# A change to a kernel

A Trainium2 kernel in Tile. Each change is traced through the code before it is run; then its result is given, and at the end why.

## The inputs

From the reference program:

~~~python
D_MODEL = 1024
BATCH = 1
SEQ = 2048
DEPTH = 1
CHUNK = 64
D_SSM = D_MODEL // 2
SSM_GROUP = 16
N_SSM_GROUPS = D_SSM // SSM_GROUP
SSM_STATE = 64
D_RWKV = D_MODEL // 2
RWKV_HEAD = 64
N_RWKV_HEADS = D_RWKV // RWKV_HEAD
DECAY_LORA = 64
AAA_LORA = 64
GATE_LORA = 128
D_RWKV_IN = 3 * D_RWKV + GATE_LORA + DECAY_LORA + AAA_LORA
D_IN = D_SSM + D_RWKV_IN + 2 * D_MODEL
D_FF = 4 * D_MODEL
RMS_EPS = 1e-6
GN_EPS = 64e-5
L2_EPS = 1e-12
MIN_NEG_REAL = -1e-4
kernel_name = "hybrid_s5_rwkv7_gated_block"
_first_inputs = setup_inputs
_narrow_inputs = setup_inputs
~~~

The reference program's inputs, by name, type and shape:

~~~text
x: float32 [1, 2048, 1024]
norm1_g: float32 [1, 1024]
w_in: float32 [1, 1024, 4352]
lam_re: float32 [1, 32, 64]
lam_im: float32 [1, 32, 64]
log_dt: float32 [1, 32]
b_re: float32 [1, 32, 64, 16]
b_im: float32 [1, 32, 64, 16]
c_re: float32 [1, 32, 16, 64]
c_im: float32 [1, 32, 16, 64]
d_skip: float32 [1, 512]
w_glu: float32 [1, 512, 512]
b_glu: float32 [1, 512]
mu_rwkv: float32 [1, 1792]
w0: float32 [1, 512]
w2: float32 [1, 64, 512]
a0: float32 [1, 512]
a2: float32 [1, 64, 512]
g2: float32 [1, 128, 512]
k_k: float32 [1, 512]
k_a: float32 [1, 512]
r_k: float32 [1, 8, 64]
lnx_g: float32 [1, 512]
lnx_b: float32 [1, 512]
w_branch: float32 [1, 1024, 1024]
w_out: float32 [1, 1024, 1024]
norm2_g: float32 [1, 1024]
w_ff1: float32 [1, 1024, 4096]
w_ff2: float32 [1, 4096, 1024]
norm_f_g: float32 [1024]
~~~

## The kernel

This version passes the check below. Parts that the changes do not touch are left out, as marked.

~~~python
import math
from contextlib import ExitStack
import numpy as np
import concourse.bass as bass
import concourse.tile as tile
from concourse import mybir
from concourse._compat import with_exitstack
F32 = mybir.dt.float32
F32R = mybir.dt.float32r
U32 = mybir.dt.uint32
I32 = mybir.dt.int32
ACTF = mybir.ActivationFunctionType
ALU = mybir.AluOpType
PSUM = bass.MemoryType.PSUM
DRAM = bass.MemoryType.DRAM
S = 2048
DM = 1024
NK = DM // 128
WT = 512
NW = S // WT
KAPPA = math.exp(-0.5)
VEC = ["norm1_g", "mu_rwkv", "norm2_g", "b_glu", "w0", "a0", "k_k", "k_a", "r_k", "lnx_g", "lnx_b"]
VEC_N = {"norm1_g": 8, "mu_rwkv": 14, "norm2_g": 8}
VOFF = {}
# ... lines 25 to 28 left out
NVEC = _o
CST = [("ident", 128), ("r7", 16), ("bo", 128), ("bo64", 128), ("cent", 128), ("msi", 128),
       ("lvl", 320), ("i64", 64), ("rst", 512)]
COFF = {}
# ... lines 33 to 36 left out
NCST = _o
NCST_A = 144
def shape_constants():
    c = np.zeros((128, NCST), np.float32)
    def put(n, a):
        o, w = COFF[n]
        c[:, o:o + w] = a
# ... lines 44 to 58 left out
    put("rst", np.tile((np.arange(128) % 64 != 0).astype(np.float32), 4)[None, :])
    return np.concatenate([c, lv[0].astype(np.float32)], 1)
NCST_T = NCST + 64
def weave(main, *others, ratio=1):
    others = [g for g in others if g is not None]
    for _ in main:
        for _ in range(ratio):
            for g in list(others):
                if next(g, StopIteration) is StopIteration:
                    others.remove(g)
    for g in others:
        for _ in g:
            pass
def robin(*gens):
    gens = [g for g in gens if g is not None]
    live = [g for g in gens if not getattr(g, "side", False)]
    while live:
        for g in list(gens):
            if next(g, StopIteration) is StopIteration:
                gens.remove(g)
                if g in live:
                    live.remove(g)
class Side:
    side = True
    def __init__(self, g):
        self.g = g
    def __next__(self):
        return next(self.g)
    def __iter__(self):
        return self
class Late:
    def __init__(self, n=1):
        self.q, self.n = [], n
    def put(self, f):
        self.q.append(f)
        while len(self.q) > self.n:
            self.q.pop(0)()
    def flush(self):
        while self.q:
            self.q.pop(0)()
def mm3(nc, ps, wh, wl, xh, xl, start, stop):
    nc.tensor.matmul(ps, wh, xl, start=start, stop=False)
    nc.tensor.matmul(ps, wl, xh, start=False, stop=False)
    nc.tensor.matmul(ps, wh, xh, start=False, stop=stop)
class Net:
    pass
def split_const(x, n):
    parts = []
    for i in range(n):
        if i < n - 1:
            m, e = math.frexp(x)
            p = math.ldexp(round(m * 512), e - 9)
        else:
            p = x
        parts.append(p)
        x -= p
    return parts
def rms_scale(nc, pool, K, xt, name, sq):
    ss = pool.tile([128, 1], F32, tag="ss", name=f"ss{name}")
    nc.scalar.activation(sq, xt, ACTF.Square, accum_out=ss)
    rs = pool.tile([128, 1], F32, tag="rs", name=f"rs{name}")
    nc.gpsimd.tensor_scalar(rs, ss, 1.0 / DM, 1e-6, op0=ALU.mult, op1=ALU.add)
    rq = pool.tile([128, 1], F32, tag="rq", name=f"rq{name}")
    nc.gpsimd.tensor_tensor(rq, rs, K.mhalf, op=ALU.pow)
    return rq
def s5_stream(tc, nc, K, io, u_d, z_d, pool, ps):
    NP = 2
    st = pool.tile([128, 32], F32, name="lam")
    nc.sync.dma_start(st, io["lam"])
    ldt = pool.tile([128, 16], F32, name="ldt")
    for e in range(2):
        nc.sync.dma_start(ldt[64 * e:64 * e + 64, :], io["ldt"][e:e + 1, :].partition_broadcast(64))
    bc = pool.tile([128, 4, 16, 16], F32, name="bc")
    nc.sync.dma_start(bc, io["bc"])
    dsk = pool.tile([128, 512], F32, name="dsk")
    nc.sync.dma_start(dsk, io["dsk"].partition_broadcast(128))
    yield
    def t16(n):
        return pool.tile([128, 16], F32, name=n)
    V = nc.vector
# ... lines 139 to 141 left out
    MAGIC = 12582912.0
    en, er, ep, ex = t16("en"), t16("er"), t16("ep"), t16("ex")
    ei = [pool.tile([128, 16], I32, name=f"ei{i}") for i in range(2)]
# ... lines 145 to 148 left out
        V.tensor_scalar(en, en, MAGIC, None, op0=ALU.add)
        V.tensor_scalar(en, en, MAGIC, None, op0=ALU.subtract)
# ... lines 151 to 156 left out
        V.tensor_scalar(ep, ep, 1.0, None, op0=ALU.add)
        V.tensor_scalar(ex, en, -126.0, 127.0, op0=ALU.max, op1=ALU.min)
        V.tensor_tensor(en, en, ex, op=ALU.subtract)
# ... lines 160 to 167 left out
    V.tensor_tensor(al, lr, dt, op=ALU.mult)
    V.tensor_tensor(th, li, dt, op=ALU.mult)
    exp16(mag, al)
    kq, r0 = t16("kq"), t16("r0")
    V.tensor_scalar(kq, th, 1.0 / (2.0 * math.pi), None, op0=ALU.mult)
    V.tensor_scalar(kq, kq, MAGIC, None, op0=ALU.add)
    V.tensor_scalar(kq, kq, MAGIC, None, op0=ALU.subtract)
# ... lines 175 to 185 left out
    PW = pool.tile([128, 2, 9, 16], F32, name="PW")
    PR = pool.tile([128, 2, 9, 16], F32, name="PR")
    A8 = pool.tile([128, 2, 16, 16], F32, name="A8")
    NI = pool.tile([128, 2, 16, 16], F32, name="NI")
# ... lines 190 to 194 left out
    def cmul(orr, oi, ar, ai, br, bi):
        V.tensor_tensor(c1, ai, bi, op=ALU.mult)
        V.tensor_tensor(c2, ai, br, op=ALU.mult)
        V.tensor_tensor(orr, ar, br, op=ALU.mult)
        V.tensor_tensor(oi, ar, bi, op=ALU.mult)
        V.tensor_tensor(orr, orr, c1, op=ALU.subtract)
        V.tensor_tensor(oi, oi, c2, op=ALU.add)
# ... lines 202 to 213 left out
    V.tensor_tensor(den, lr, lr, op=ALU.mult)
    V.tensor_tensor(c1, li, li, op=ALU.mult)
    V.tensor_tensor(den, den, c1, op=ALU.add)
    V.reciprocal(den, den)
    V.tensor_scalar(xm1, PW[:, 0, 1, :], 1.0, None, op0=ALU.subtract)
    V.tensor_tensor(c1, xm1, lr, op=ALU.mult)
    V.tensor_tensor(c2, PW[:, 1, 1, :], li, op=ALU.mult)
    V.tensor_tensor(c1, c1, c2, op=ALU.add)
    V.tensor_tensor(qr, c1, den, op=ALU.mult)
    V.tensor_tensor(c1, PW[:, 1, 1, :], lr, op=ALU.mult)
    V.tensor_tensor(c2, xm1, li, op=ALU.mult)
    V.tensor_tensor(c1, c1, c2, op=ALU.subtract)
    V.tensor_tensor(qi, c1, den, op=ALU.mult)
    bb = pool.tile([128, 2, 16, 16], F32, name="bb")
    t256 = pool.tile([128, 16, 16], F32, tag="tg", name="t256")
# ... lines 229 to 236 left out
    CB = pool.tile([128, 2, NP, 2, 16], F32, name="CB")
    FB = pool.tile([128, 2, NP, 2, 8, 16], F32, name="FB")
    X = pool.tile([128, 2, NP, 257], F32, name="X")
    TZ = pool.tile([128, 8, 2 * NP, 16], F32, name="TZ")
# ... lines 241 to 245 left out
    def s5ps(n):
        return ps.tile([128, 512], F32, tag="s5", name=n)
    def prev_x(c0):
        return X[:, :, :, c0:c0 + 128]
    for q in range(16 // NP):
# ... lines 251 to 253 left out
        ut = pool.tile([128, 2, 8, fw], F32, tag="ut", name=f"ut{q}")
        for hf in range(2):
            nc.sync.dma_start(ut[:, hf], u_d.rearrange("(h c t) f -> h c t f", h=2, t=8)[hf, :, :, f0:f0 + fw])
        G = pool.tile([128, 2, NP, 8, 16], F32, tag="G", name=f"G{q}")
        tg = pool.tile([128, NP, 8, 16], F32, tag="tg", name=f"tg{q}")
        shp = [128, NP, 8, 16]
        def pw(a, i, lo):
            return a[:, i, lo:lo + 8, p0:p0 + NP].rearrange("p t g -> p g t").unsqueeze(3).to_broadcast(shp)
        def mb(a, i):
            return a[:, i, p0:p0 + NP, :].unsqueeze(2).to_broadcast(shp)
        V.tensor_tensor(G[:, 0], pw(PR, 0, 1), mb(bb, 0), op=ALU.mult)
        V.tensor_tensor(tg, pw(PR, 1, 1), mb(bb, 1), op=ALU.mult)
        V.tensor_tensor(G[:, 0], G[:, 0], tg, op=ALU.subtract)
        V.tensor_tensor(G[:, 1], pw(PR, 0, 1), mb(bb, 1), op=ALU.mult)
        V.tensor_tensor(tg, pw(PR, 1, 1), mb(bb, 0), op=ALU.mult)
# ... lines 269 to 273 left out
        F0 = pool.tile([128, 2, NP, 8, 16], F32, tag="F0", name=f"F0{q}")
        V.tensor_tensor(F0[:, 0], pw(PW, 0, 1), mb(bc, 2), op=ALU.mult)
        V.tensor_tensor(tg, pw(PW, 1, 1), mb(bc, 3), op=ALU.mult)
        V.tensor_tensor(F0[:, 0], F0[:, 0], tg, op=ALU.subtract)
        V.tensor_tensor(F0[:, 1], pw(PW, 1, 1), mb(bc, 2), op=ALU.mult)
        V.tensor_tensor(tg, pw(PW, 0, 1), mb(bc, 3), op=ALU.mult)
# ... lines 280 to 292 left out
        E = pool.tile([128, 2, NP, 128], F32, tag="E", name=f"E{q}")
# ... lines 294 to 299 left out
        KK = pool.tile([128, 2 * NP, 16], F32, tag="KK", name=f"KK{q}")
# ... lines 301 to 306 left out
        ug = pool.tile([128, 2, 2 * NP, 8, 16], F32, tag="ug", name=f"ug{q}")
# ... lines 308 to 310 left out
        uT = pool.tile([128, 2 * NP, 256], F32, tag="uT", name=f"uT{q}")
        for half in range(NP):
# ... lines 313 to 328 left out
        XB = X[:, :, :, 1:257].rearrange("p r g (b i) -> p r g b i", i=16)
        m1 = pool.tile([128, 2, NP, 16], F32, tag="m1", name=f"m1{q}")
        m2 = pool.tile([128, 2, NP, 16], F32, tag="m2", name=f"m2{q}")
        def cof(a, ri, k, n):
            return a[:, ri, k, p0:p0 + NP].unsqueeze(2).to_broadcast([128, NP, n])
        def caxpy(dst, src, k, n, d1, d2):
            for ri in range(2):
                V.tensor_tensor(d1[:, ri, :, 0:n], src[ri], cof(A8, 0, k, n), op=ALU.mult)
                V.tensor_tensor(d2[:, ri, :, 0:n], src[1 - ri], cof(NI, ri, k, n), op=ALU.mult)
            V.tensor_tensor(d1[:, :, :, 0:n], d1[:, :, :, 0:n], d2[:, :, :, 0:n], op=ALU.add)
            V.tensor_tensor(dst, dst, d1[:, :, :, 0:n], op=ALU.add)
# ... lines 340 to 347 left out
        f1 = pool.tile([128, 15, 15], F32, tag="f1", name=f"f1{q}")
        f2 = pool.tile([128, 15, 15], F32, tag="f2", name=f"f2{q}")
        for g in range(NP):
            for ri in range(2):
                def pwb(a, r):
                    return a[:, r, 0:15, p0 + g].unsqueeze(1).to_broadcast([128, 15, 15])
                def car(r):
                    return XB[:, r, g, 0:15, 15:16].to_broadcast([128, 15, 15])
# ... lines 356 to 361 left out
        zt = pool.tile([128, 2, 8, fw], F32, tag="ut", name=f"zt{q}")
# ... lines 363 to 378 left out
def phase_a(tc, nc, K, io, u_d, pm_d, h_d, z_d):
    with ExitStack() as st:
        hpool = st.enter_context(tc.tile_pool(name="a_h", bufs=1))
        psm = st.enter_context(tc.tile_pool(name="a_psm", bufs=4, space=PSUM))
        pss = st.enter_context(tc.tile_pool(name="a_pss", bufs=4, space=PSUM))
        HH = [hpool.tile([128, NK, S // 2], F32R, name=f"hh{i}") for i in range(2)]
        HL = [hpool.tile([128, NK, S // 2], F32R, name=f"hl{i}") for i in range(2)]
        g1 = K.vec("norm1_g")
        with ExitStack() as s2:
            np_ = s2.enter_context(tc.tile_pool(name="a_n", bufs=2))
            wuh = np_.tile([128, 4, NK, 128], F32R, name="wuh", bufs=1)
            wul = np_.tile([128, 4, NK, 128], F32R, name="wul", bufs=1)
            def norm_window(w):
                xn = []
                for i in range(4):
                    t = 4 * w + i
                    xt = np_.tile([128, DM], F32, tag="xt", name=f"xt{t}")
                    nc.sync.dma_start(xt, io["x"][128 * t:128 * t + 128, :])
                    xs = np_.tile([128, DM], F32, tag="xn", name=f"xn{t}", bufs=5)
# ... lines 398 to 402 left out
                for k in range(NK):
                    pt = pss.tile([128, 512], F32, tag="s5", name=f"pt{w}_{k}")
# ... lines 405 to 414 left out
            def do_spill():
                while spill:
                    w = spill.pop(0)
                    o = 512 * (w % 2)
                    nc.sync.dma_start(h_d[0, w], HH[w // 2][:, :, o:o + 512].bitcast(F32))
                    nc.sync.dma_start(h_d[1, w], HL[w // 2][:, :, o:o + 512].bitcast(F32))
            def u_half(h):
                late = Late()
                for t in range(8):
                    pu = psm.tile([128, 512], F32, tag="mm", name=f"u{h}_{t}")
# ... lines 425 to 433 left out
                    us = np_.tile([128, 512], F32, tag="us", name=f"us{h}_{t}")
# ... lines 435 to 439 left out
            def wu_load():
                for m in range(4):
                    wr = np_.tile([128, NK, 128], F32, tag="wur", name=f"wur{m}")
                    nc.sync.dma_start(wr, io["win"][m])
                    nc.vector.tensor_copy(wuh[:, m], wr)
                    nc.gpsimd.tensor_tensor(wul[:, m], wr, wuh[:, m], op=ALU.subtract)
                    yield
            weave(norm_window(0))
            weave(norm_window(1), wu_load())
            def rest():
                yield from norm_window(2)
                yield from norm_window(3)
# ... lines 452 to 454 left out
        wp = st.enter_context(tc.tile_pool(name="a_w", bufs=2))
        sp = st.enter_context(tc.tile_pool(name="a_s5", bufs=1))
        mu = K.vec("mu_rwkv")
        om = wp.tile([128, 14], F32, name="om", bufs=1)
        nc.vector.tensor_scalar(om, mu, -1.0, 1.0, op0=ALU.mult, op1=ALU.add)
        def load(m):
            wr = wp.tile([128, NK, 128], F32, tag="wr", name=f"wr{m}")
            nc.sync.dma_start(wr, io["win"][m])
            wh = wp.tile([128, NK, 128], F32R, tag="wh", name=f"wh{m}")
            wl = wp.tile([128, NK, 128], F32R, tag="wl", name=f"wl{m}")
            nc.scalar.copy(wh, wr)
            nc.gpsimd.tensor_tensor(wl, wr, wh, op=ALU.subtract)
            return wh, wl
        def dense():
            nxt = load(4)
            late = Late()
            for m in range(4, 18):
# ... lines 472 to 476 left out
                for w in range(NW):
                    pp = psm.tile([128, 512], F32, tag="mm", name=f"p{m}_{w}")
# ... lines 479 to 484 left out
                    sg = wp.tile([128, 512], F32, tag="sg", name=f"sg{m}_{w}", bufs=3)
# ... lines 486 to 491 left out
                    if w < NW - 1:
                        last = wp.tile([128, 1], F32, tag="lc", name=f"lc{m}_{w}")
# ... lines 494 to 499 left out
def phase_b(tc, nc, K, io, pm_d, ob_d, h_d, gt_d):
    V, A, P, T = nc.vector, nc.scalar, nc.gpsimd, nc.tensor
    NS = S // 128
    with ExitStack() as st:
        cp = st.enter_context(tc.tile_pool(name="b_c", bufs=1))
        ep = st.enter_context(tc.tile_pool(name="b_e", bufs=1))
        xp = st.enter_context(tc.tile_pool(name="b_x", bufs=3))
        ip = st.enter_context(tc.tile_pool(name="b_i", bufs=1))
        gw = st.enter_context(tc.tile_pool(name="b_w", bufs=1))
        psd = st.enter_context(tc.tile_pool(name="b_pd", bufs=2, space=PSUM))
        psg = st.enter_context(tc.tile_pool(name="b_pg", bufs=2, space=PSUM))
        psi = st.enter_context(tc.tile_pool(name="b_pi", bufs=2, space=PSUM))
        psc = st.enter_context(tc.tile_pool(name="b_pc", bufs=1, space=PSUM))
        psy = st.enter_context(tc.tile_pool(name="b_py", bufs=1, space=PSUM))
        ct = cp.tile([128, NCST_T], F32, name="cstb")
        nc.sync.dma_start(ct, io["cst"])
        def cst(n):
            o, w = COFF[n]
            return ct[:, o:o + w]
# ... lines 519 to 525 left out
        lora = cp.tile([128, 512], F32, name="lora")
        nc.sync.dma_start(lora, io["lora"])
        g2 = cp.tile([128, 512], F32, name="g2")
# ... lines 529 to 531 left out
        ika = cp.tile([128, 4], F32, name="ika")
        V.tensor_scalar(ika, k_a, -1.0, 1.0, op0=ALU.mult, op1=ALU.add)
        geps = cp.tile([128, 1], F32, name="geps")
        P.memset(geps, 64e-5)
        cmid = cp.tile([128, 4, 2 * NS + 1], F32, name="cmid")
        eend = cp.tile([128, 4, 2 * NS + 1], F32, name="eend")
        gam = cp.tile([128, 4, 2 * NS + 1], F32, name="gam")
        P.memset(eend, 0.0)
        SB = [cp.tile([128, 4, 128], F32, name=f"SB{i}") for i in range(2)]
        for t in SB:
            P.memset(t, 0.0)
        def gps(n):
            return psg.tile([128, 512], F32, tag="g", name=n)
        D = [dict() for _ in range(NS)]
        def load(s):
            d = D[s]
            for i, n in enumerate(("rm", "km", "vm")):
                d[n] = xp.tile([128, 4, 128], F32, tag=n, name=f"{n}{s}", bufs=3 if n == "vm" else 2)
                nc.sync.dma_start(d[n], pm_d[512 * i:512 * i + 512, 128 * s:128 * s + 128].rearrange(
                    "(h p) t -> p h t", p=128))
            d["xl"] = ep.tile([128, 2, 128], F32, tag="xl", name=f"xl{s}", bufs=2)
            nc.sync.dma_start(d["xl"], pm_d[1536:1792, 128 * s:128 * s + 128].rearrange("(h p) t -> p h t", p=128))
        def fl(a):
            return a.rearrange("p h t -> p (h t)")
        def elem(s):
# ... lines 557 to 562 left out
            def tmp(n):
                return ep.tile([128, 4, 128], F32, tag=n, name=f"{n}{s}")
            A.activation(xl[0:64, 1, :], xl[0:64, 1, :], ACTF.Tanh)
            sg = xp.tile([128, 128], F32, tag="sgx", name=f"sgx{s}", bufs=3)
# ... lines 567 to 575 left out
            sig, aa = tmp("sig"), xp.tile([128, 4, 128], F32, tag="aa", name=f"aa{s}", bufs=2)
# ... lines 577 to 605 left out
            for h in range(4):
                kf = ep.tile([128, 128], F32, tag=f"kf{h}", name=f"kf{s}_{h}")
# ... lines 608 to 612 left out
            AR = xp.tile([128, 4, 2, 128], F32, tag="AR", name=f"AR{s}")
# ... lines 614 to 635 left out
            kt = xp.tile([128, 4, 128], F32, tag="kt", name=f"kt{s}", bufs=2)
            V.tensor_tensor(fl(kt), fl(km), fl(e3), op=ALU.mult)
            d["kt"] = kt
            bv = xp.tile([128, 4, 128], F32, tag="bv", name=f"bv{s}", bufs=3)
# ... lines 640 to 642 left out
        def inv(s):
            d = D[s]
            AR, bt, kt, vm = d["AR"], d["bt"], d["kt"], d["vm"]
            VU = ip.tile([128, 2, 512], F32, tag="VU", name=f"VU{s}", bufs=2)
            KB = ip.tile([128, 2, 512], F32, tag="KB", name=f"KB{s}", bufs=2)
            TM = [ip.tile([128, 4, 2, 2, 64], F32, tag=f"TM{c}", name=f"TM{c}_{s}", bufs=2) for c in range(2)]
# ... lines 649 to 662 left out
            Y = ip.tile([128, 8, 64], F32, tag="Y", name=f"Y{s}", bufs=2)
            X = ip.tile([128, 8, 64], F32, tag="X", name=f"X{s}", bufs=1)
# ... lines 665 to 697 left out
            MV = ip.tile([128, 512], F32, tag="MV", name=f"MV{s}", bufs=2)
# ... lines 699 to 702 left out
        def levels(s, bs):
            d = D[s]
            TM, X, Y = d["TM"], d["X"], d["Y"]
            for b in bs:
                pp = psi.tile([128, 512], F32, tag="i", name=f"P{s}_{b}")
                for c in range(2):
                    tc_ = slice(64 * c, 64 * c + 64)
                    for h in range(8):
                        T.matmul(pp[tc_, 64 * h:64 * h + 64], TM[c][tc_, h // 2, h % 2, 0, :], X[tc_, h, :],
                                 start=True, stop=True)
                Ps = ip.tile([128, 8, 64], F32, tag="Ps", name=f"Ps{s}_{b}", bufs=2)
                A.copy(Ps.rearrange("p h t -> p (h t)"), pp)
                yield
                dp = psi.tile([128, 512], F32, tag="i", name=f"D{s}_{b}")
                for c in range(2):
                    tc_ = slice(64 * c, 64 * c + 64)
                    for h in range(8):
                        T.matmul(dp[tc_, 64 * h:64 * h + 64], Ps[tc_, h, :], Y[tc_, h, :], start=True, stop=True)
                V.copy_predicated(Y, lvl[b].unsqueeze(1).to_broadcast([128, 8, 64]),
                                  dp.rearrange("p (h t) -> p h t", h=8))
# ... lines 723 to 725 left out
        def chain(s):
            d = D[s]
            AR, VU, KB, TM, Y, MV = d["AR"], d["VU"], d["KB"], d["TM"], d["Y"], d["MV"]
            yp = psy.tile([128, 512], F32, tag="y", name=f"y{s}")
            for c in range(2):
                n = 2 * s + c
                tc_ = slice(64 * c, 64 * c + 64)
                S0, S1 = SB[n % 2], SB[(n + 1) % 2]
                rp = psc.tile([128, 512], F32, tag="c", name=f"R{n}")
                for h in range(4):
                    T.matmul(rp[tc_, 128 * h:128 * h + 128], AR[:, h, 0, tc_], S0[:, h, :], start=True, stop=True)
                R = ip.tile([128, 512], F32, tag="R", name=f"Rs{n}", bufs=2)
                V.tensor_tensor(R[tc_, :], rp[tc_, :], MV[tc_, :], op=ALU.add)
                yield
                up = psc.tile([128, 512], F32, tag="c", name=f"U{n}")
                for h in range(8):
                    T.matmul(up[tc_, 64 * h:64 * h + 64], Y[tc_, h, :], R[tc_, 64 * h:64 * h + 64],
                             start=True, stop=True)
                A.copy(VU[tc_, c, :], up[tc_, :])
                yield
                if n < 2 * NS - 1:
                    sp = psc.tile([128, 512], F32, tag="c", name=f"S{n}")
                    for h in range(4):
                        for e in range(2):
                            o = 128 * h + 64 * e
                            T.matmul(sp[64 * e:64 * e + 64, 64 * h:64 * h + 64], KB[:, c, o:o + 64],
                                     VU[:, c, o:o + 64], start=True, stop=True)
                for h in range(4):
                    for e in range(2):
                        er = slice(64 * e, 64 * e + 64)
                        o = 128 * h + 64 * e
                        yo = yp[er, 128 * h + 64 * c:128 * h + 64 * c + 64]
                        T.matmul(yo, S0[:, h, er], AR[:, h, 1, tc_], start=True, stop=False)
                        T.matmul(yo, VU[:, c, o:o + 64], TM[c][:, h, e, 1, :], start=False, stop=True)
                if n < 2 * NS - 1:
                    for e in range(2):
                        er = slice(64 * e, 64 * e + 64)
                        V.tensor_tensor(S1[er, :, er], S0[er, :, er],
                                        sp[er, 0:256].rearrange("p (h t) -> p h t", h=4), op=ALU.add)
# ... lines 765 to 767 left out
            ys = ip.tile([128, 512], F32, tag="ys", name=f"ys{s}", bufs=2)
            A.copy(ys, yp)
            y2 = ip.tile([128, 512], F32, tag="y2", name=f"y2{s}")
            A.activation(y2, yp, ACTF.Square)
            yield
            vp = gps(f"var{s}")
            T.matmul(vp, bo64, y2, start=True, stop=True)
            A.activation(y2, vp, ACTF.Sqrt, bias=geps)
            yield
            V.reciprocal(y2[:, 0:256], y2[:, 0:256])
# ... lines 778 to 782 left out
            for h in range(4):
                T.matmul(gp[:, 128 * h:128 * h + 128], g2[:, 128 * h:128 * h + 128], d["sgx"], start=True, stop=True)
            bv = d["bv"]
            for h in range(4):
                hs = slice(128 * h, 128 * h + 128)
                V.tensor_scalar(ys[:, hs], ys[:, hs], lg[:, h:h + 1], lb[:, h:h + 1], op0=ALU.mult, op1=ALU.add)
            P.tensor_tensor(ys, ys, fl(bv), op=ALU.add)
            yield
# ... lines 791 to 794 left out
        def gates():
            late = Late()
            def loadw(m):
                wr = gw.tile([128, NK, 128], F32, tag="wr", name=f"gwr{m}")
                nc.sync.dma_start(wr, io["win"][18 + m % 16])
                wh = gw.tile([128, NK, 128], F32R, tag="wh", name=f"gwh{m}", bufs=2)
                wl = gw.tile([128, NK, 128], F32R, tag="wl", name=f"gwl{m}", bufs=2)
                A.copy(wh, wr)
                P.tensor_tensor(wl, wr, wh, op=ALU.subtract)
                return wh, wl
            nxt = None
            for w in range(NW):
                hs = []
                for k in range(NK):
                    r = []
                    for i in range(2):
                        t = gw.tile([128, 512], F32R, tag=f"h{i}{k}", name=f"gh{w}_{i}{k}")
                        nc.sync.dma_start(t.bitcast(F32), h_d[i, w, :, k, :])
                        r.append(t)
                    hs.append(r)
                if nxt is None:
                    nxt = loadw(0)
                for _ in range(5):
                    yield
                for m in range(16):
                    wh, wl = nxt
                    j = 16 * w + m
                    if j + 1 < 16 * NW:
                        nxt = loadw(j + 1)
                    pp = psd.tile([128, 512], F32, tag="d", name=f"gp{j}")
                    for k in range(NK):
                        mm3(nc, pp, wh[:, k], wl[:, k], hs[k][0], hs[k][1], k == 0, k == NK - 1)
                        if k % 2 and k < NK - 1:
                            yield
                    sg = gw.tile([128, 512], F32, tag="sg", name=f"gs{j}", bufs=2)
                    A.copy(sg, pp)
                    late.put(lambda m=m, w=w, sg=sg: nc.sync.dma_start(
                        gt_d[128 * m:128 * m + 128, 512 * w:512 * w + 512], sg))
                    yield
            late.flush()
        gg = Side(gates())
        for i in range(NS + 2):
            robin(elem(i) if i < NS else None, gg,
                  chain(i - 2) if i >= 2 else None,
                  inv(i - 1) if 0 <= i - 1 < NS else None)
        for _ in gg:
            pass
def phase_c(tc, nc, K, io, z_d, oa_d, ob_d, gt_d, x1_d):
    V, A, P, T = nc.vector, nc.scalar, nc.gpsimd, nc.tensor
    with ExitStack() as st:
        psm = st.enter_context(tc.tile_pool(name="c_m", bufs=8, space=PSUM))
        wp = st.enter_context(tc.tile_pool(name="c_w", bufs=1))
        wbh = wp.tile([128, 8, NK, 128], F32R, name="wbh")
        wbl = wp.tile([128, 8, NK, 128], F32R, name="wbl")
        def bank(n):
            return psm.tile([128, 512], F32, tag="m", name=n)
        def load_wbr():
            for f in range(8):
                wr = wp.tile([128, NK, 128], F32, tag="wr", name=f"wbr{f}", bufs=2)
                nc.sync.dma_start(wr, io["wbr"][f])
                A.copy(wbh[:, f], wr)
                P.tensor_tensor(wbl[:, f], wr, wbh[:, f], op=ALU.subtract)
                yield
        op = st.enter_context(tc.tile_pool(name="c_o", bufs=1))
        def loado(w):
            r = []
            ts = slice(512 * w, 512 * w + 512)
            for i, src in enumerate((oa_d, ob_d)):
                t = op.tile([128, 4, 512], F32, tag="or", name=f"or{w}_{i}", bufs=2)
                nc.sync.dma_start(t, src[:, ts].rearrange("(k p) t -> p k t", p=128))
                r.append(t)
            return r
        def splito(w, r):
            oh = op.tile([128, 8, 512], F32R, tag="oh", name=f"oh{w}")
            ol = op.tile([128, 8, 512], F32R, tag="ol", name=f"ol{w}")
            cur[:] = [oh, ol]
            for k in range(8):
                A.copy(oh[:, k], r[k // 4][:, k % 4])
                V.tensor_tensor(ol[:, k], r[k // 4][:, k % 4], oh[:, k], op=ALU.subtract)
                yield
        cur = []
        with ExitStack() as s2:
            gp = s2.enter_context(tc.tile_pool(name="c_g", bufs=2))
            wgh = gp.tile([128, 4, 512], F32R, name="wgh", bufs=1)
            wgl = gp.tile([128, 4, 512], F32R, name="wgl", bufs=1)
            bg = K.vec("b_glu")
            def loadz(w):
                zs = []
                for i in range(4):
                    zt = gp.tile([128, 512], F32, tag="zt", name=f"zt{w}_{i}", bufs=8)
                    nc.sync.dma_start(zt, z_d[512 * w + 128 * i:512 * w + 128 * i + 128, :])
                    zs.append(zt)
                return zs
            def tr(w, zs):
                z32 = gp.tile([128, 4, 512], F32, tag="z32", name=f"z32{w}")
                zh = gp.tile([128, 4, 512], F32R, tag="zh", name=f"zh{w}")
                zl = gp.tile([128, 4, 512], F32R, tag="zl", name=f"zl{w}")
                for k in range(4):
                    pt = bank(f"zt{w}_{k}")
                    for i in range(4):
                        T.transpose(pt[:, 128 * i:128 * i + 128], zs[i][:, 128 * k:128 * k + 128], K.ident)
                    A.copy(zh[:, k], pt)
                    V.tensor_copy(z32[:, k], pt)
                    P.tensor_tensor(zl[:, k], z32[:, k], zh[:, k], op=ALU.subtract)
                return z32, zh, zl
            late = Late()
            def glu():
                zs = loadz(0)
                wr = [wp.tile([128, NK, 128], F32, tag="wr", name=f"wgr{k}", bufs=2) for k in range(2)]
# ... lines 904 to 908 left out
                for k in range(4):
                    A.copy(wgh[:, k], wr[k // 2][:, k % 2])
                    V.tensor_tensor(wgl[:, k], wr[k // 2][:, k % 2], wgh[:, k], op=ALU.subtract)
                yield
                for w in range(NW):
                    z32, zh, zl = zc
                    for m in range(4):
                        pp = bank(f"g{w}_{m}")
                        for k in range(4):
                            ws = slice(128 * m, 128 * m + 128)
                            mm3(nc, pp, wgh[:, k, ws], wgl[:, k, ws], zh[:, k], zl[:, k], k == 0, k == 3)
                        sg = gp.tile([128, 512], F32, tag="sg", name=f"sg{w}_{m}", bufs=3)
                        A.activation(sg, pp, ACTF.Sigmoid, bias=bg[:, m:m + 1])
                        V.tensor_tensor(sg, sg, z32[:, m], op=ALU.mult)
                        late.put(lambda w=w, m=m, sg=sg: nc.sync.dma_start(
                            oa_d[128 * m:128 * m + 128, 512 * w:512 * w + 512], sg))
                        if m == 1 and w + 1 < NW:
                            zc = tr(w + 1, nz)
                            if w + 2 < NW:
                                nz = loadz(w + 2)
                        if w == NW - 1:
                            if m == 0:
                                sp = splito(0, loado(0))
                            for _ in range(2):
                                next(sp)
                        yield
            weave(glu(), load_wbr())
            late.flush()
        xp = st.enter_context(tc.tile_pool(name="c_x", bufs=2))
        def loadg(f, w):
            ts = slice(512 * w, 512 * w + 512)
            r = []
            for i in range(2):
                t = xp.tile([128, 512], F32, tag=f"g{i}", name=f"g{i}_{w}_{f}", bufs=2)
                nc.sync.dma_start(t, gt_d[1024 * i + 128 * f:1024 * i + 128 * f + 128, ts])
                r.append(t)
            return r
        def loadw(n, k):
            wr = xp.tile([128, 512], F32, tag="wor", name=f"wor{n}_{k}", bufs=2)
            nc.sync.dma_start(wr, io["wout"][n % 2, k])
            wh = xp.tile([128, 512], F32R, tag="woh", name=f"woh{n}_{k}", bufs=3)
            wl = xp.tile([128, 512], F32R, tag="wol", name=f"wol{n}_{k}", bufs=3)
            A.copy(wh, wr)
            P.tensor_tensor(wl, wr, wh, op=ALU.subtract)
            return wh, wl
        late = Late(4)
        gts = loadg(0, 0)
        for w in range(NW):
# ... lines 957 to 959 left out
            mh = [xp.tile([128, 512], F32R, tag=f"mh{f}", name=f"mh{w}_{f}", bufs=1) for f in range(8)]
            ml = [xp.tile([128, 512], F32R, tag=f"ml{f}", name=f"ml{w}_{f}", bufs=1) for f in range(8)]
            wq = []
            for f in range(8):
                g = gts
                if f < 7 or w + 1 < NW:
                    gts = loadg((f + 1) % 8, w + (f + 1) // 8)
                for i in range(2):
                    pp = bank(f"b{w}_{f}_{i}")
                    for k in range(4):
                        kk = 4 * i + k
                        mm3(nc, pp, wbh[:, f, kk], wbl[:, f, kk], oh[:, kk], ol[:, kk], k == 0, k == 3)
                    A.activation(g[i], g[i], ACTF.Sigmoid)
                    V.tensor_tensor(g[i], g[i], pp, op=ALU.mult)
                P.tensor_tensor(g[0], g[0], g[1], op=ALU.add)
                A.copy(mh[f], g[0])
                V.tensor_tensor(ml[f], g[0], mh[f], op=ALU.subtract)
                if f == 3:
                    late.flush()
                if f >= 6:
                    wq.append(loadw(0, f - 6))
            sp = splito(w + 1, raw) if w + 1 < NW else iter(())
            for n in range(2):
                po = [bank(f"o{w}_{n}_{i}") for i in range(4)]
                xs = []
                for k in range(8):
                    wh, wl = wq.pop(0)
                    j = 8 * n + k + 2
                    if j < 16:
                        wq.append(loadw(j // 8, j % 8))
                    next(sp, None)
                    if k == 4:
                        late.flush()
                    if k >= 4:
                        i = k - 4
                        t0 = 512 * w + 128 * i
                        xt = xp.tile([128, 512], F32, tag="xt", name=f"xt{w}_{n}_{i}", bufs=4)
                        nc.sync.dma_start(xt, io["x"][t0:t0 + 128, 512 * n:512 * n + 512])
                        xs.append(xt)
                    for i in range(4):
                        mm3(nc, po[i], mh[k][:, 128 * i:128 * i + 128], ml[k][:, 128 * i:128 * i + 128], wh, wl,
                            k == 0, k == 7)
                for i in range(4):
                    t0 = 512 * w + 128 * i
                    V.tensor_tensor(xs[i], xs[i], po[i], op=ALU.add)
                    late.put(lambda t0=t0, n=n, xt=xs[i]: nc.sync.dma_start(
                        x1_d[t0:t0 + 128, 512 * n:512 * n + 512], xt))
        late.flush()
def phase_d(tc, nc, K, io, x1_d, out):
    V, A, P, T = nc.vector, nc.scalar, nc.gpsimd, nc.tensor
    HS = S // 2
    NT = HS // 128
    FB = 2
    NF = 32
    with ExitStack() as st:
        ps1 = st.enter_context(tc.tile_pool(name="d_1", bufs=4, space=PSUM))
        ps2 = st.enter_context(tc.tile_pool(name="d_2", bufs=4, space=PSUM))
        hp = st.enter_context(tc.tile_pool(name="d_h", bufs=1))
        wp = st.enter_context(tc.tile_pool(name="d_w", bufs=2))
        xp = st.enter_context(tc.tile_pool(name="d_x", bufs=2))
        g2 = K.vec("norm2_g")
        nfg = hp.tile([128, DM], F32, name="nfg")
        nc.sync.dma_start(nfg, io["nfg"].partition_broadcast(128))
        def load1(m):
            wr = wp.tile([128, NK, 128], F32, tag="w1r", name=f"w1r{m}", bufs=1)
            nc.sync.dma_start(wr, io["w1"][m % NF])
            wh = wp.tile([128, NK, 128], F32R, tag="w1h", name=f"w1h{m}")
            wl = wp.tile([128, NK, 128], F32R, tag="w1l", name=f"w1l{m}")
            A.copy(wh, wr)
            P.tensor_tensor(wl, wr, wh, op=ALU.subtract)
            return wh, wl
        def load2(m):
            wr = wp.tile([128, DM], F32, tag="w2r", name=f"w2r{m}", bufs=1)
            nc.sync.dma_start(wr, io["w2"][m % NF])
            wh = wp.tile([128, DM], F32R, tag="w2h", name=f"w2h{m}", bufs=3)
            wl = wp.tile([128, DM], F32R, tag="w2l", name=f"w2l{m}", bufs=3)
            A.copy(wh, wr)
            V.tensor_tensor(wl, wr, wh, op=ALU.subtract)
            return wh, wl
        n1 = load1(0)
        for half in range(2):
            acc = []
            hh = [hp.tile([128, NK, 512], F32R, tag=f"hh{i}", name=f"hh{half}_{i}") for i in range(2)]
            hl = [hp.tile([128, NK, 512], F32R, tag=f"hl{i}", name=f"hl{half}_{i}") for i in range(2)]
            for wi in range(2):
                xn = []
                for i in range(4):
                    t = 4 * wi + i
                    ac = hp.tile([128, DM], F32, tag=f"acc{t}", name=f"acc{half}_{t}")
                    r0 = half * HS + 128 * t
                    nc.sync.dma_start(ac, x1_d[r0:r0 + 128, :])
                    xs = xp.tile([128, DM], F32, tag="xn", name=f"dxn{half}_{t}", bufs=4)
                    rq = rms_scale(nc, xp, K, ac, f"d{half}_{t}", xs)
                    V.tensor_scalar(xs, ac, rq, None, op0=ALU.mult)
                    acc.append(ac)
                    xn.append(xs)
                for k in range(NK):
                    pt = ps2.tile([128, 512], F32, tag="2", name=f"dpt{half}_{wi}_{k}")
                    for i in range(4):
                        T.transpose(pt[:, 128 * i:128 * i + 128], xn[i][:, 128 * k:128 * k + 128], K.ident)
                    A.activation(hh[wi][:, k], pt, ACTF.Copy, scale=g2[:, k:k + 1])
                    V.scalar_tensor_tensor(hl[wi][:, k], pt, g2[:, k:k + 1], hh[wi][:, k], op0=ALU.mult,
                                           op1=ALU.subtract)
            def ff1(m):
                nonlocal n1
                wh, wl = n1
                gm = half * NF + m
                if gm + 1 < 2 * NF:
                    n1 = load1(gm + 1)
                mh = hp.tile([128, HS], F32R, tag=f"mh{m % (2 * FB)}", name=f"mh{gm}")
                ml = hp.tile([128, HS], F32R, tag=f"ml{m % (2 * FB)}", name=f"ml{gm}")
                for wi in range(2):
                    pp = ps1.tile([128, 512], F32, tag="1", name=f"f{gm}_{wi}")
                    for k in range(NK):
                        mm3(nc, pp, wh[:, k], wl[:, k], hh[wi][:, k], hl[wi][:, k], k == 0, k == NK - 1)
                    r = xp.tile([128, 512], F32, tag="r", name=f"r{gm}_{wi}")
                    A.activation(r, pp, ACTF.Relu)
                    ws = slice(512 * wi, 512 * wi + 512)
                    P.tensor_tensor(r, r, r, op=ALU.mult)
                    A.copy(mh[:, ws], r)
                    V.tensor_tensor(ml[:, ws], r, mh[:, ws], op=ALU.subtract)
                return mh, ml
            def ff2(mids, ws2, last):
                for t in range(NT):
                    tsl = slice(128 * t, 128 * t + 128)
                    for n in range(2):
                        ns = slice(512 * n, 512 * n + 512)
                        pp = ps2.tile([128, 512], F32, tag="2", name=f"s{half}_{t}_{n}")
                        for j in range(FB):
                            mm3(nc, pp, mids[j][0][:, tsl], mids[j][1][:, tsl], ws2[j][0][:, ns], ws2[j][1][:, ns],
                                j == 0, j == FB - 1)
                        V.tensor_tensor(acc[t][:, ns], acc[t][:, ns], pp, op=ALU.add)
                    if last:
                        jk = xp.tile([128, DM], F32, tag="xn", name=f"jk{half}_{t}", bufs=4)
                        rq = rms_scale(nc, xp, K, acc[t], f"e{half}_{t}", jk)
                        V.scalar_tensor_tensor(acc[t], acc[t], rq, nfg, op0=ALU.mult, op1=ALU.mult)
                        r0 = half * HS + 128 * t
                        nc.sync.dma_start(out[r0:r0 + 128, :], acc[t])
            NB = NF // FB
            prev = None
            for b in range(NB):
                mids = [ff1(b * FB + j) for j in range(FB)]
                if prev is not None:
                    ff2(*prev, False)
                prev = (mids, [load2(half * NF + b * FB + j) for j in range(FB)])
            ff2(*prev, True)
def setup(tc, nc, st, io):
    K = Net()
    cp = st.enter_context(tc.tile_pool(name="glob", bufs=1))
    ca = cp.tile([128, NCST_A], F32, name="csta")
    nc.sync.dma_start(ca, io["cst"][:, 0:NCST_A])
    vec = cp.tile([128, NVEC], F32, name="vec")
    nc.sync.dma_start(vec, io["vec"])
    K.ident = ca[:, 0:128]
    K.r7 = ca[:, 128:144]
    K.mhalf = cp.tile([128, 1], F32, name="mhalf")
    nc.gpsimd.memset(K.mhalf, -0.5)
    K.vec = lambda n: vec[:, VOFF[n]:VOFF[n] + VEC_N.get(n, 4)]
    return K
def lay_out(inputs):
# ... lines 1120 to 1122 left out
    def cols(a):
        return a.reshape(-1, 128).T
    o["x"] = c(f["x"].reshape(S, DM))
    o["vec"] = c(np.concatenate([cols(f[n].reshape(-1)) for n in VEC], 1))
    o["win"] = c(f["w_in"][0].reshape(8, 128, 34, 128).transpose(2, 1, 0, 3))
    o["wglu"] = c(f["w_glu"][0].reshape(4, 128, 512).transpose(1, 0, 2))
    o["wbr"] = c(f["w_branch"][0].reshape(8, 128, 8, 128).transpose(2, 1, 0, 3))
    o["wout"] = c(f["w_out"][0].reshape(8, 128, 2, 512).transpose(2, 0, 1, 3))
    o["w1"] = c(f["w_ff1"][0].reshape(8, 128, 32, 128).transpose(2, 1, 0, 3))
    o["w2"] = c(f["w_ff2"][0].reshape(32, 128, 1024))
    o["lam"] = c(np.concatenate([cols(f["lam_re"].reshape(-1)), cols(f["lam_im"].reshape(-1))], 1))
    o["ldt"] = c(f["log_dt"].reshape(16, 2).T)
    o["dsk"] = c(f["d_skip"].reshape(1, 512))
    def ep(a):
        return a.reshape(16, 128, 16).transpose(1, 0, 2)
# ... lines 1138 to 1140 left out
    o["g2"] = c(f["g2"][0])
    o["nfg"] = c(f["norm_f_g"].reshape(1, DM))
    o["cst"] = shape_constants()
    return o
@with_exitstack
def tile_hybrid_block(ctx: ExitStack, tc: tile.TileContext, io: dict, out: bass.AP):
    nc = tc.nc
    dp = ctx.enter_context(tc.tile_pool(name="dram", bufs=1, space=DRAM))
    u_d = dp.tile([S, 512], F32, name="u_d")
    pm_d = dp.tile([1792, S], F32, name="pm_d")
    gt_d = dp.tile([2 * DM, S], F32, name="gt_d")
    h_d = dp.tile([2, NW, 128, NK, WT], F32, name="h_d")
    z_d = dp.tile([S, 512], F32, name="z_d")
    ob_d = dp.tile([512, S], F32, name="ob_d")
    oa_d = dp.tile([512, S], F32, name="oa_d")
    x1_d = dp.tile([S, DM], F32, name="x1_d")
    with tc.manual_schedule():
        K = setup(tc, nc, ctx, io)
        phase_a(tc, nc, K, io, u_d, pm_d, h_d, z_d)
        phase_b(tc, nc, K, io, pm_d, ob_d, h_d, gt_d)
        phase_c(tc, nc, K, io, z_d, oa_d, ob_d, gt_d, x1_d)
        phase_d(tc, nc, K, io, x1_d, out)
_OUTS = [((S, DM), 'float32')]
def kernel(**inputs):
    import concourse.bacc as _bacc
    from concourse.bass_utils import run_bass_kernel_spmd as _run
    nc = _bacc.Bacc("TRN2", target_bir_lowering=False, num_devices=1)
    laid = lay_out(inputs)
    arrays, io = {}, {}
    for name, a in laid.items():
        arrays[f"in_{name}_dram"] = a
        io[name] = nc.dram_tensor(f"in_{name}_dram", a.shape, mybir.dt.from_np(a.dtype), kind="ExternalInput").ap()
    out = nc.dram_tensor("out_0_dram", _OUTS[0][0], F32, kind="ExternalOutput").ap()
    with tile.TileContext(nc) as tc:
        tile_hybrid_block(tc, io, out)
    r = _run(nc, [arrays], core_ids=[0])
    return r.results[0]["out_0_dram"].reshape(1, S, DM)
~~~

## The check

Each version is built for the chip and then run in the instruction-level simulator with its race detector on. The run must end, and the outputs must be finite and agree with the reference within bounds. A version can fail by a data race, a semaphore race, a deadlock, NaN or inf, wrong values, a read of memory that it has not written, or a refusal by the build. The simulator fills memory that was never written with NaN and refuses most reads of bytes that still belong to an earlier tile. Tile gives a tile its slot at its first write; tiles of one tag take their slots in the order in which the code first writes them, while other ready work may be reordered; a deadlock over slots is found when the kernel is built. The race detector takes semaphore waits and drains, with what follows from them, as order. Queue order serves between TensorE's matmuls and transposes, except in the row-tile case below; on another engine it does not order a compute instruction's write after an earlier compute instruction's read, whatever the distance. It also counts as data races, when nothing orders them, two engines on one PSUM bank and 32-partition quadrant, reads included; two matmuls from different row tiles of one tiling mode into one bank and quadrant; and two Pool instructions in which different Q7 cores both read or both write the same 16 partitions, the cores being counted from each operand's start partition. A wait on an engine's compute instruction covers its earlier compute instructions. Most reads of SBUF or PSUM bytes last written under another tensor's name are refused, padding included.

## Change 1, to the kernel above

~~~diff
--- before.py
+++ after.py
@@ -976,8 +976,8 @@
                 V.tensor_tensor(ml[f], g[0], mh[f], op=ALU.subtract)
                 if f == 3:
                     late.flush()
-                if f >= 6:
-                    wq.append(loadw(0, f - 6))
+                if f in (4, 5):
+                    wq.append(loadw(0, f - 4))
             sp = splito(w + 1, raw) if w + 1 < NW else iter(())
             for n in range(2):
                 po = [bank(f"o{w}_{n}_{i}") for i in range(4)]
@@ -1036,49 +1036,60 @@
             A.copy(wh, wr)
             V.tensor_tensor(wl, wr, wh, op=ALU.subtract)
             return wh, wl
-        n1 = load1(0)
-        for half in range(2):
-            acc = []
-            hh = [hp.tile([128, NK, 512], F32R, tag=f"hh{i}", name=f"hh{half}_{i}") for i in range(2)]
-            hl = [hp.tile([128, NK, 512], F32R, tag=f"hl{i}", name=f"hl{half}_{i}") for i in range(2)]
+        def norm(half, hh, hl):
             for wi in range(2):
+                hh.append(hp.tile([128, NK, 512], F32R, tag=f"hh{wi}", name=f"hh{half}_{wi}"))
+                hl.append(hp.tile([128, NK, 512], F32R, tag=f"hl{wi}", name=f"hl{half}_{wi}"))
                 xn = []
                 for i in range(4):
                     t = 4 * wi + i
-                    ac = hp.tile([128, DM], F32, tag=f"acc{t}", name=f"acc{half}_{t}")
                     r0 = half * HS + 128 * t
-                    nc.sync.dma_start(ac, x1_d[r0:r0 + 128, :])
                     xs = xp.tile([128, DM], F32, tag="xn", name=f"dxn{half}_{t}", bufs=4)
-                    rq = rms_scale(nc, xp, K, ac, f"d{half}_{t}", xs)
-                    V.tensor_scalar(xs, ac, rq, None, op0=ALU.mult)
-                    acc.append(ac)
-                    xn.append(xs)
+                    nc.sync.dma_start(xs, x1_d[r0:r0 + 128, :])
+                    jk = xp.tile([128, DM], F32, tag="jk", name=f"jk{half}_{t}", bufs=1)
+                    rq = rms_scale(nc, xp, K, xs, f"d{half}_{t}", jk)
+                    xn.append((xs, rq))
+                yield
+                for i in range(4):
+                    A.activation(xn[i][0], xn[i][0], ACTF.Copy, scale=xn[i][1])
+                    if i % 2:
+                        yield
                 for k in range(NK):
                     pt = ps2.tile([128, 512], F32, tag="2", name=f"dpt{half}_{wi}_{k}")
                     for i in range(4):
-                        T.transpose(pt[:, 128 * i:128 * i + 128], xn[i][:, 128 * k:128 * k + 128], K.ident)
+                        T.transpose(pt[:, 128 * i:128 * i + 128], xn[i][0][:, 128 * k:128 * k + 128], K.ident)
                     A.activation(hh[wi][:, k], pt, ACTF.Copy, scale=g2[:, k:k + 1])
                     V.scalar_tensor_tensor(hl[wi][:, k], pt, g2[:, k:k + 1], hh[wi][:, k], op0=ALU.mult,
                                            op1=ALU.subtract)
-            def ff1(m):
-                nonlocal n1
-                wh, wl = n1
-                gm = half * NF + m
-                if gm + 1 < 2 * NF:
-                    n1 = load1(gm + 1)
-                mh = hp.tile([128, HS], F32R, tag=f"mh{m % (2 * FB)}", name=f"mh{gm}")
-                ml = hp.tile([128, HS], F32R, tag=f"ml{m % (2 * FB)}", name=f"ml{gm}")
-                for wi in range(2):
-                    pp = ps1.tile([128, 512], F32, tag="1", name=f"f{gm}_{wi}")
-                    for k in range(NK):
-                        mm3(nc, pp, wh[:, k], wl[:, k], hh[wi][:, k], hl[wi][:, k], k == 0, k == NK - 1)
-                    r = xp.tile([128, 512], F32, tag="r", name=f"r{gm}_{wi}")
-                    A.activation(r, pp, ACTF.Relu)
-                    ws = slice(512 * wi, 512 * wi + 512)
-                    P.tensor_tensor(r, r, r, op=ALU.mult)
-                    A.copy(mh[:, ws], r)
-                    V.tensor_tensor(ml[:, ws], r, mh[:, ws], op=ALU.subtract)
-                return mh, ml
+                    if k % 2:
+                        yield
+        late = Late(1)
+        nxt = [load1(0)]
+        def half_block(half, hh, hl, nrm, tail):
+            def mid(m):
+                return (hp.tile([128, HS], F32R, tag=f"mh{m % (2 * FB)}", name=f"mh{half}_{m}"),
+                        hp.tile([128, HS], F32R, tag=f"ml{m % (2 * FB)}", name=f"ml{half}_{m}"))
+            def more(m):
+                gm = half * NF + m + 1
+                if gm < 2 * NF:
+                    nxt.append(load1(gm))
+            def ff1(m, wi, w1, md):
+                wh, wl = w1
+                pp = ps1.tile([128, 512], F32, tag="1", name=f"f{half}_{m}_{wi}")
+                for k in range(NK):
+                    mm3(nc, pp, wh[:, k], wl[:, k], hh[wi][:, k], hl[wi][:, k], k == 0, k == NK - 1)
+                r = xp.tile([128, 512], F32, tag="r", name=f"r{half}_{m}_{wi}")
+                A.activation(r, pp, ACTF.Relu)
+                ws = slice(512 * wi, 512 * wi + 512)
+                P.tensor_tensor(r, r, r, op=ALU.mult)
+                A.copy(md[0][:, ws], r)
+                V.tensor_tensor(md[1][:, ws], r, md[0][:, ws], op=ALU.subtract)
+            def fin(t):
+                jk = xp.tile([128, DM], F32, tag="jk", name=f"fj{half}_{t}", bufs=1)
+                rq = rms_scale(nc, xp, K, acc[t], f"e{half}_{t}", jk)
+                V.scalar_tensor_tensor(acc[t], acc[t], rq, nfg, op0=ALU.mult, op1=ALU.mult)
+                r0 = half * HS + 128 * t
+                late.put(lambda r0=r0, a=acc[t]: nc.sync.dma_start(out[r0:r0 + 128, :], a))
             def ff2(mids, ws2, last):
                 for t in range(NT):
                     tsl = slice(128 * t, 128 * t + 128)
@@ -1089,20 +1100,61 @@
                             mm3(nc, pp, mids[j][0][:, tsl], mids[j][1][:, tsl], ws2[j][0][:, ns], ws2[j][1][:, ns],
                                 j == 0, j == FB - 1)
                         V.tensor_tensor(acc[t][:, ns], acc[t][:, ns], pp, op=ALU.add)
-                    if last:
-                        jk = xp.tile([128, DM], F32, tag="xn", name=f"jk{half}_{t}", bufs=4)
-                        rq = rms_scale(nc, xp, K, acc[t], f"e{half}_{t}", jk)
-                        V.scalar_tensor_tensor(acc[t], acc[t], rq, nfg, op0=ALU.mult, op1=ALU.mult)
+                    if last and t:
+                        fin(t - 1)
+                    yield
+                if last:
+                    fin(NT - 1)
+            acc = []
+            prev = None
+            for b in range(NF // FB):
+                ms = [b * FB + j for j in range(FB)]
+                mids = [mid(m) for m in ms]
+                if b == 0:
+                    w1 = [nxt.pop(0)]
+                    for m in ms[1:]:
+                        more(m - 1)
+                        w1.append(nxt.pop(0))
+                    for j, m in enumerate(ms):
+                        ff1(m, 0, w1[j], mids[j])
+                        for _ in range(2 if j == 0 else 9):
+                            next(nrm, None)
+                    for j, m in enumerate(ms):
+                        ff1(m, 1, w1[j], mids[j])
+                        if j == FB - 1:
+                            more(m)
+                    late.flush()
+                    for t in range(NT):
+                        acc.append(hp.tile([128, DM], F32, tag=f"acc{t}", name=f"acc{half}_{t}"))
                         r0 = half * HS + 128 * t
-                        nc.sync.dma_start(out[r0:r0 + 128, :], acc[t])
-            NB = NF // FB
-            prev = None
-            for b in range(NB):
-                mids = [ff1(b * FB + j) for j in range(FB)]
+                        nc.sync.dma_start(acc[t], x1_d[r0:r0 + 128, :])
+                else:
+                    for j, m in enumerate(ms):
+                        w1 = nxt.pop(0)
+                        more(m)
+                        for wi in range(2):
+                            ff1(m, wi, w1, mids[j])
                 if prev is not None:
-                    ff2(*prev, False)
-                prev = (mids, [load2(half * NF + b * FB + j) for j in range(FB)])
-            ff2(*prev, True)
+                    if b < NF // FB - 1:
+                        for _ in ff2(*prev, False):
+                            pass
+                    else:
+                        ws2 = [load2(half * NF + ms[0])]
+                        for _ in ff2(*prev, False):
+                            next(tail, None)
+                        ws2.append(load2(half * NF + ms[1]))
+                        for _ in ff2(mids, ws2, True):
+                            next(tail, None)
+                if b < NF // FB - 1:
+                    prev = (mids, [load2(half * NF + m) for m in ms])
+        hs = [([], []), ([], [])]
+        n0 = norm(0, *hs[0])
+        n1 = norm(1, *hs[1])
+        for _ in range(7):
+            next(n0)
+        half_block(0, *hs[0], n0, n1)
+        half_block(1, *hs[1], n1, iter(()))
+        late.flush()
 def setup(tc, nc, st, io):
     K = Net()
     cp = st.enter_context(tc.tile_pool(name="glob", bufs=1))
~~~

### Trace

**Step 1. Hunks in order.**
- Phase c: `loadw(0, …)` moves from f = 6, 7 to f = 4, 5; it touches tags `wor` (2), `woh` and `wol` (3).
- Phase d norm: it becomes a generator. It loads x1 into `xn` (4), uses a new tag `jk` (1), scales on ACT in place, and keeps four (xs, rq) pairs.
- Phase d ff1: the weights come from the list `nxt`, `mid` names the tiles, and `fin` plus `Late(1)` delay the output DMA.
- Phase d ff2: it becomes a generator whose steps alternate with `tail`. `acc` is loaded at b = 0, and the last block loads its w2 tiles one at a time.
- Driver: `n0` gets 7 steps, then two `half_block` calls and a flush.

**Step 2. Phase c.** Does the earlier load change which weights are popped? At f = 4, 5 the queue receives k = 0, 1, as before. At n = 0, k = 0 one tile is popped and j = 2 is appended: three live tiles on three slots. For w > 0 the reused slots belong to the previous window's matmuls, which are already written in the code. Closed.

**Step 3. Generator counts.** Each `wi` yields once after the loads, twice while scaling and four times over k, so 7, and 14 in all. Seven calls of `next(n0)` end at k = 7 of wi = 0, so hh[0] and hl[0] are complete before `ff1(0, 0, …)`. After it come 2 steps (8, 9), and after `ff1(1, 0, …)` 9 more: five yields, then the end. hh[1] is therefore complete before `ff1(m, 1, …)`. For half 1, the last block gives `tail` 8 + 8 = 16 steps, which exhausts n1. The steps on `nrm` in the second call return None. No matmul reads an unwritten k slice.

**Step 4. Tags hh and hl, one slot each.** n1 writes hh1_0 while half 0 is finishing. Does a later ff1 of half 0 still read hh0_0? At b = 15 both ff1 calls per m precede `for _ in ff2(*prev, False): next(tail, None)`, so the last reader is earlier in the code. Closed by that order.

**Step 5. Weight queue.** At b = 0, w1 holds m = 0 and, through `more(0)`, m = 1: two slots. `more(1)` follows the last ff1 of both. At m = 2 the pop gives 2 and `more(2)` loads 3. At m = 31 of half 0, gm = 32 is loaded for half 1; at gm = 64 nothing is loaded. For w2 at b = 15, tiles 28, 29 and 30 fill three slots; `load2` of 31 follows all of `ff2(prev)`, which frees 28. Indices and slots agree.

**Step 6. mids.** Tags go by m % 4. b = 14 uses 0 and 1, b = 15 uses 2 and 3, and half 1's b = 0 writes 0 and 1 after ff2 of b = 14. Both wi halves are written before ff2 reads columns 128·t. Closed.

**Step 7. acc and the delayed store.** Could acc1_t overwrite acc0_t before its output DMA? `late.flush()` precedes the new `acc` DMAs, so every store of half 0 is already in the code and Tile orders the reuse behind it. `fin(t - 1)` follows both adds of t − 1, and `fin(NT - 1)` comes after the loop. The lambda binds `a=acc[t]`. The final flush issues the last store. acc is filled at b = 0, and the first add is at b = 1.

**Step 8. Four rq tiles on two slots.** `rms_scale` gives `rq` the pool's bufs=2, but four are made before `scale=xn[i][1]` reads the first. Does this deadlock?
- Pool order: rs0, rq0, rs1, rq1, rs2, rq2, rs3, rq3.
- ACT order: Sq0 to Sq3, then scale0 to scale3.
- rq2 needs scale0's release. scale0 needs rq0 and Sq3 ahead of it on ACT.
- Sq3 needs the slot of ss1, freed by rs1, which stands before rq2 on Pool.

So ACT reaches scale0 while Pool stands at rq2; then rq2 proceeds, and rq3 follows scale1. The engine queues form no cycle. At build, scale0 is ready work that can pass the blocked rq2. If `manual_schedule()` forced strict global code order, it would stick, but no printed line says so.

**Step 9. The same tags inside the tail.** n1's 8th step makes rq4 to rq7, with scale4 and scale5 at the 9th. Between them is `load2` of 31, whose ACT copy waits for ff2(prev) matmuls. Those need V's adds, and neither waits for rq6.
- At t = 1 `fin(0)` writes an `rq`, needing scale6, which is only in the 10th step.
- On ACT, Square of acc[0] precedes scale6; it needs the adds on V and the ss6 slot, freed by rs6.
- rs6 precedes rq6 on Pool, and rq6 needs only scale4.

Therefore scale6 runs, then rq for acc[0], then V's product. In half 0, scale4 and scale5 come directly after the loads, before the next Relu and Pool square. No cycle.

**Step 10. xn, jk and PSUM.** The wi = 1 loads need the four xn slots, whose last readers are the transposes of wi = 0, already written. `jk` is only ever written by Square, so one slot frees at once. ps2 tiles of norm and ff2 interleave only at yields, where the norm's `pt` has its readers in the code.

**Step 11. Operands.** ACT Copy in place with a [128, 1] fp32 SBUF scale is legal; an ACTIVATE takes a per-partition pointer scale in the Trainium skill's ScalarE page. Pool touches no PSUM. The scaling arithmetic is unchanged in meaning.

**Step 12. Space, bytes per partition.**
- d_h: hh and hl 65536, acc 32768, mh and ml 32768, nfg 4096: 135168.
- d_w: 20480 + 28672 = 49152.
- d_x: xn 16384, jk 4096, r 4096, six small tiles of 32: 24768.
- glob: 576 + 256 + 32 = 864.

The sum is 209952. The Trainium skill's SBUF page gives about 208 KiB usable, which leaves about 2,900. It fits.

**Step 13. Weighing.** Lines are left out of phases a and b, but the change does not reach them. The riskiest new access is the write of rq2 into rq0's slot while scale0 is still ahead in the code. It is closed by ACT needing only rs1 and rq0 to reach `A.activation(xn[i][0], xn[i][0], ACTF.Copy, scale=xn[i][1])`. The residual risk is a build-time slot deadlock there, with the thin space margin next. The forecast is that the version passes.

Verdict before the run: it passes the check (chance of passing: 70 in 100).

### Result

The version passed the check.

## Why change 1 passed

A near version deadlocked:

~~~text
DeadlockException: Deadlock detected!
Tile s0_2_0_23279 (needed by I-23280, InstMatmult from kernel.py::100) is waiting for a slot of tag '2' of pool 'd_2' (bufs=4); all of that tag's slots are held by s0_0_0_23207, s0_0_1_23215, s0_1_0_23261, s0_1_1_23269.
Tile w2h31_23203 (needed by I-23205, InstTensorCopy from kernel.py::1036) is waiting for a slot of tag 'w2h' of pool 'd_w' (bufs=3); all of that tag's slots are held by w2h28_23049, w2h29_23055, w2h30_23197.
Tile dxn1_4_23435 (needed by I-23436, InstDMACopy from kernel.py::1048) is waiting for a slot of tag 'xn' of pool 'd_x' (bufs=4); all of that tag's slots are held by dxn1_0_23225, dxn1_1_23234, dxn1_2_23243, dxn1_3_23252.
[cut]
~~~

From that version to this one:

~~~diff
--- before.py
+++ after.py
@@ -1124,4 +1124,5 @@
                         if j == FB - 1:
                             more(m)
+                    late.flush()
                     for t in range(NT):
                         acc.append(hp.tile([128, DM], F32, tag=f"acc{t}", name=f"acc{half}_{t}"))
@@ -1139,7 +1140,9 @@
                             pass
                     else:
-                        ws2 = [load2(half * NF + m) for m in ms]
-                        weave(ff2(*prev, False), tail)
-                        for i, _ in enumerate(ff2(mids, ws2, True)):
+                        ws2 = [load2(half * NF + ms[0])]
+                        for _ in ff2(*prev, False):
+                            next(tail, None)
+                        ws2.append(load2(half * NF + ms[1]))
+                        for _ in ff2(mids, ws2, True):
                             next(tail, None)
                 if b < NF // FB - 1:
~~~

The easiest place to break is the last block of each half, where four w2 tiles pass through three slots (`bufs=3`). When it begins, `prev` holds w2 tiles 28 and 29, and `ws2 = [load2(half * NF + ms[0])]` takes the third slot with 30. Tile 31 can only take the slot of 28, which every t of `ff2(*prev, False)` reads. `ws2.append(load2(half * NF + ms[1]))` stands after that whole loop, so the copy of 31 stands ahead of none of the work that frees its slot.

The near version loaded both tiles first. Its message says that w2h31, needed by I-23205, waits on w2h28, w2h29 and w2h30. Line 1036 is `A.copy(wh, wr)`. The code then queues `V.tensor_tensor(wl, wr, wh, op=ALU.subtract)` ahead of the adds into `acc`. Likely Vector stops there, so s0_0_0 to s0_1_1 keep the four PSUM slots, s0_2_0 never starts, and 28 is never released. dxn1_4 is likely a consequence: its slots wait on scaling queued on ACT behind I-23205.

The deciding rule comes from message and code: under `manual_schedule()`, neither a tile's first write nor an instruction that waits for it may stand, on its engine, ahead of work that the freeing of its slot needs. The deadlock is found at build, so nothing reaches a chip.

The trace in hindsight. The forecast was right. Step 5 decided it: "`load2` of 31 follows all of `ff2(prev)`, which frees 28" is the very order whose absence deadlocked the near version. It did not follow the link through Vector's subtract and the adds. The repair also adds `late.flush()`, on which step 7 rests, and replaces `weave` by a plain loop; the part of the message shown reports neither. The counts hold on recounting: 14 yields per norm, 16 tail steps, 209952 bytes with about 2,900 left. Step 8 rested on an unprinted point, whether `manual_schedule()` forces one global order. The pass settles that four `rq` tiles on two slots do not deadlock the build, and that the space fits. Step 13 ranked the `rq` slots as the riskiest access and did not name the w2 slots, where the near version failed.

To carry over. When a change under `manual_schedule()` prefetches one more tile of a tag than it has slots, check that nothing queued behind the first write of the extra tile, or behind an instruction that waits for it, is needed by the last reader of the tile it replaces.
